# A change to a kernel

A Trainium2 kernel in raw Bass. Each change is traced through the code before it is run; then its result is given, and at the end why.

## The inputs

From the reference program:

~~~python
D_MODEL = 1024
BATCH = 1
SEQ = 2048
DEPTH = 1
CHUNK = 64
ROPE_THETA = 10000.0
A_HEADS = 8
A_KV_HEADS = 2
A_HEAD_DIM = 64
A_WINDOW = 128
A_WINDOW_CHUNKS = A_WINDOW // CHUNK
B_HEADS = 4
B_HEAD_DIM = 64
B_V_DIM = 2 * B_HEAD_DIM
Q_BLOCK = 128
N_GROUPS = 4
EXPERTS_PER_GROUP = 8
N_EXPERTS = N_GROUPS * EXPERTS_PER_GROUP
TOP_K = 2
EXPERT_FF = 512
ALPHA = (2.0 * DEPTH) ** 0.25
BETA = (8.0 * DEPTH) ** -0.25
LN_EPS = 1e-5
RMS_EPS = 1e-5
NEG_INF = -1e30
A_Q_W = A_HEADS * A_HEAD_DIM
A_KV_W = A_KV_HEADS * A_HEAD_DIM
B_QK_W = B_HEADS * 2 * B_HEAD_DIM
B_V_W = B_HEADS * B_V_DIM
GATE_W = 2 * D_MODEL
IN_SIZES = [A_Q_W, A_KV_W, A_KV_W, B_QK_W, B_QK_W, B_V_W, GATE_W]
IN_W = sum(IN_SIZES)
IN_SPLITS = [int(v) for v in np.cumsum(IN_SIZES[:-1])]
kernel_name = 'hybrid_swa_sink_diffattn_hmoe_deepnorm'
_drawn_inputs = setup_inputs
def setup_inputs(seed: int = 0) -> dict:
    key = jax.random.key(seed)
    ks = jax.random.split(key, 24)
    L, D = DEPTH, D_MODEL
    f32 = jnp.float32
    nrm = lambda k, shape, std: (jax.random.normal(k, shape, f32) * std)
    x = jax.random.normal(ks[0], (BATCH, SEQ, D), f32)
    offs = jax.random.randint(ks[1], (BATCH, 1), 0, 1024, dtype=jnp.int32)
    positions = (jnp.arange(SEQ, dtype=jnp.int32)[None, :] + offs).astype(jnp.int32)
    return {
        'x': x,
        'positions': positions,
        'w_in': nrm(ks[2], (L, D, IN_W), D ** -0.5),
        'b_gate': nrm(ks[3], (L, GATE_W), 0.02),
        'sinks': nrm(ks[4], (L, A_HEADS), 0.5),
        'lambda_q1': nrm(ks[5], (L, B_HEAD_DIM), 0.1),
        'lambda_k1': nrm(ks[6], (L, B_HEAD_DIM), 0.1),
        'lambda_q2': nrm(ks[7], (L, B_HEAD_DIM), 0.1),
        'lambda_k2': nrm(ks[8], (L, B_HEAD_DIM), 0.1),
        'subln_g': 1.0 + nrm(ks[9], (L, B_V_DIM), 0.02),
        'w_proj_a': nrm(ks[10], (L, A_Q_W, D), BETA * A_Q_W ** -0.5),
        'w_proj_b': nrm(ks[11], (L, B_V_W, D), BETA * B_V_W ** -0.5),
        'w_out': nrm(ks[12], (L, D, D), BETA * D ** -0.5),
        'ln1_g': 1.0 + nrm(ks[13], (L, D), 0.02),
        'ln1_b': nrm(ks[14], (L, D), 0.02),
        'w_group': nrm(ks[15], (L, D, N_GROUPS), D ** -0.5),
        'b_group': nrm(ks[16], (L, N_GROUPS), 0.01),
        'w_router': nrm(ks[17], (L, D, N_EXPERTS), D ** -0.5),
        'b_router': nrm(ks[18], (L, N_EXPERTS), 0.01),
        'w_gate_up': nrm(ks[19], (L, N_EXPERTS, D, 2 * EXPERT_FF), D ** -0.5),
        'w_down': nrm(ks[20], (L, N_EXPERTS, EXPERT_FF, D), BETA * EXPERT_FF ** -0.5),
        'ln2_g': 1.0 + nrm(ks[21], (L, D), 0.02),
        'ln2_b': nrm(ks[22], (L, D), 0.02),
    }
def setup_inputs(seed=0):
    import zlib
    import numpy as np
    out = dict(_drawn_inputs(seed))
    spreads = {}
    factors = {'b_gate': 8.0,
     'sinks': 200.0,
     'lambda_q1': 176.275,
     'lambda_k1': 3.495,
     'lambda_q2': 4.37,
     'lambda_k2': 5.533,
     'subln_g': 20.618,
     'b_group': 22.554,
     'b_router': 15.597,
     'ln2_g': 20.683,
     'ln2_b': 21.381,
     'w_proj_a': 4.61}
    for name, (base, spread) in spreads.items():
        noise = np.random.default_rng([zlib.crc32(name.encode()), seed]).standard_normal(out[name].shape)
        drawn = base * np.exp(spread * noise) if base else spread * noise
        out[name] = __import__('jax').numpy.asarray(drawn.astype(out[name].dtype))
    for name, factor in factors.items():
        out[name] = (out[name] * factor).astype(out[name].dtype)
    return out
~~~

## The kernel

This version passes the check below. Parts that the changes do not touch are left out, as marked.

~~~python
import math
from contextlib import ExitStack
import numpy as np
import concourse.bass as bass
from concourse import mybir
from concourse.alu_op_type import AluOpType as ALU
F32 = mybir.dt.float32
F32R = mybir.dt.float32r
I32 = mybir.dt.int32
ACT = mybir.ActivationFunctionType
AX = mybir.AxisListType
P = 128
SEQ = 2048
D = 1024
KD = D // P
NT = SEQ // P
CHUNK = 64
HD = 64
HALF = HD // 2
A_HEADS = 8
A_KV = 2
B_HEADS = 4
BV = 128
NG = 4
EPG = 8
NE = NG * EPG
FF = 512
# ... lines 28 to 32 left out
A_Q = A_HEADS * HD
A_K = A_KV * HD
B_QK = B_HEADS * 2 * HD
B_V = B_HEADS * BV
QKV = A_Q + 2 * A_K + 2 * B_QK + B_V
GATE = 2 * D
BANK = 512
GROUPS = [(0, 512, 0), (512, 128, 128), (768, 512, 0), (1280, 512, 0), (1792, 0, 512)]
NPIECE = 2 * B_QK // P
MAXT = (2 * SEQ) // P + NE - 1
class Phase:
    def __init__(self, nc, name):
        self.nc, self.name, self.ctx, self.used = nc, name, ExitStack(), []
# ... lines 46 to 54 left out
    def sb(self, name, shape, dt=F32):
        return self.ctx.enter_context(self.nc.sbuf_tensor(f"{self.name}_{name}", shape, dt))
    def ps(self, name, shape, dt=F32):
        return self.ctx.enter_context(self.nc.psum_tensor(f"{self.name}_{name}", shape, dt))
    def sem(self, name):
        self.used.append(self.nc.alloc_semaphore(f"{self.name}_{name}"))
        return self.used[-1]
    def sems(self, name, n):
        return [self.sem(f"{name}{i}") for i in range(n)]
    def block(self):
        return self.ctx.enter_context(self.nc.Block())
RAW = 4
# ... lines 67 to 73 stand in the diff
        self.w_low = ph.sb("w0_low", [P, KD, BANK], F32R)
# ... lines 75 to 81 stand in the diff
def settled(eng, passed):
    eng.sem_inc(passed, 1)
def f(ap):
    return ap.bitcast(F32)
def constants_phase(nc, ident, identr):
    with Phase(nc, "c") as ph:
# ... lines 88 to 90 left out
        def _(pool):
            nc.gpsimd.memset(ident[:], 0.0).then_inc(zeroed, 1)
# ... lines 93 to 96 left out
def project_phase(nc, x_cols, w_in, positions, inv_freq, sinks, w_hi, w_lo, cos_t, sin_t, nsin_t, ident, xt_hi, xt_lo, qk_hi, qk_lo, v_hi, v_lo, oa,
                  lambdas, chunk0):
    QK = 2
    SLOTS = KD // QK
# ... lines 101 to 108 left out
    with Phase(nc, "j") as ph:
# ... lines 110 to 123 left out
        own = ph.sb("own", [P, 2, 2, A_K], F32R)
        back = ph.sb("back", [P, 2, A_K], F32R)
        th = ph.sb("th", [P, BANK], F32R)
        tl = ph.sb("tl", [P, BANK], F32R)
# ... lines 128 to 133 left out
        w_loaded, w_his, w_los = ph.sems("w_loaded", SLOTS), ph.sem("w_his"), ph.sems("w_los", SLOTS)
        tables_in, table_step, angles, tables = ph.sem("tables_in"), ph.sem("table_step"), ph.sem("angles"), ph.sem("tables")
        pg = [ph.ps(f"pg{j}", [P, BANK]) for j in range(3)]
        pt = [ph.ps(f"pt{j}", [P, BANK]) for j in range(2)]
# ... lines 138 to 145 left out
        stored, last_stored = ph.sem("stored"), ph.sem("last_stored")
        k_kept, sink_in, sink_negated, masked = ph.sem("k_kept"), ph.sem("sink_in"), ph.sem("sink_negated"), ph.sem("masked")
        scores, maxed, summed, exped = ph.sem("scores"), ph.sem("maxed"), ph.sem("summed"), ph.sem("exped")
# ... lines 149 to 202 left out
            def load_w(j, q):
                ks_, cs, raw = part_of(j, q)
                if j:
                    sp.wait_ge(w_los[q], j)
                rows = slice(q * QK * P, (q + 1) * QK * P)
                sp.dma_start(raw, w_in[0, rows, cs].rearrange("(k p) n -> p k n", p=P)).then_inc(w_loaded[q], 16)
# ... lines 209 to 430 left out
            def high_w(j):
                for q in range(SLOTS):
                    ks_, cs, raw = part_of(j, q)
                    act.wait_ge(w_loaded[q], 16 * (j + 1))
                    nc.scalar.activation(high_of(j, ks_), raw, ACT.Copy).then_inc(w_his, 1)
# ... lines 436 to 553 left out
        def _(dve):
# ... lines 555 to 560 left out
            def low_w(j):
                for q in range(SLOTS):
                    ks_, cs, raw = part_of(j, q)
                    dve.wait_ge(w_his, SLOTS * j + q + 1)
                    nc.vector.tensor_tensor(low_of(j, ks_), raw, f(high_of(j, ks_)), ALU.subtract).then_inc(w_los[q], 1)
# ... lines 566 to 750 left out
            over_tables(0, 0, STEPS)
            low_x(0, 0)
# ... lines 753 to 759 stand in the diff
    AHEAD = 3
    groups = [(i * P + P + BANK - 1) // BANK for i in range(NQ)]
    before = [sum(groups[:i]) for i in range(NQ + 1)]
    GB = before[NQ]
    SB = MAPS * GB
# ... lines 765 to 796 left out
    def gates_from(first):
# ... lines 798 to 801 left out
        parts = {place: [] for place in places}
        for u in range(NT):
            own = [place for place in places if unit_of[place] == u]
            own = own[:-1] if len(own) > 2 else own
# ... lines 806 to 814 left out
    ended_at = [[[u for u in range(NT) if place_of[h][u, PASSES - 1][0] == n] for n in range(GB)] for h in range(B_HEADS)]
    ended_in = [[[[u for u in range(NT) if place_of[h][u, PASSES - 1] == (n, half)] for half in range(2)] for n in range(GB)]
                for h in range(B_HEADS)]
    split_at = [max(sum(place_of[h][NT - 1, 3 * k + 2]) for h in range(B_HEADS)) + 1 for k in range(KD)]
    for k in range(RAW, KD):
        split_at[k] = max(split_at[k], split_at[k - RAW] + 2)
# ... lines 821 to 829 stand in the diff
        th = ph.sb("th", [P, 2, BANK], F32R)
        tl = ph.sb("tl", [P, 2, BANK], F32R)
        g_raw = chunk0.raw
        g_wh, g_wl = ph.sb("g_wh", [P, KD, BANK], F32R), ph.sb("g_wl", [P, KD, BANK], F32R)
# ... lines 834 to 841 stand in the diff
        sums = ph.sb("sums", [P, AHEAD + 1, MAPS])
        inv = ph.sb("inv", [P, AHEAD + 1, MAPS])
        coef = ph.sb("coef", [P, AHEAD + 1])
        lam_prod = ph.sb("lam_prod", [P, 2, HD])
# ... lines 846 to 849 left out
        pt = [ph.ps(f"t{j}", [P, BANK]) for j in range(2)]
        po = ph.ps("po", [P, 2 * BV])
        pg = ph.ps("pg", [P, BANK])
        g_raw_in, g_x_in, g_bias_in, g_stored = ph.sems("g_raw_in", RAW), ph.sems("g_x_in", 2), ph.sems("g_bias_in", 2), ph.sems("g_stored", 2)
        g_w_hi, g_w_lo, g_product, g_biased, g_done = (ph.sem(n) for n in ("g_w_hi", "g_w_lo", "g_product", "g_biased", "g_done"))
        g_w_used = ph.sem("g_w_used")
        qk_loaded, v_loaded = ph.sems("qk_loaded", NCH), ph.sems("v_loaded", NCH)
        scores, copied, biased, exped = ph.sem("scores"), ph.sem("copied"), ph.sem("biased"), ph.sem("exped")
        combined, turned, t_hi, t_lo = ph.sem("combined"), ph.sem("turned"), ph.sem("t_hi"), ph.sem("t_lo")
        pv, scaled, added, stored = ph.sem("pv"), ph.sem("scaled"), ph.sem("added"), ph.sems("stored", 2)
# ... lines 860 to 863 left out
        def _(sp):
            def part(src, h, piece, c):
# ... lines 866 to 871 left out
            def load_k(h, c):
                if h:
                    sp.wait_ge(scores, SB * (h - 1) + MAPS * (before[NQ - 1] + c) + MAPS)
                for half in range(2):
                    rows = slice(half * HD, (half + 1) * HD)
# ... lines 877 to 884 left out
            def load_w(h, k):
                if KD * h + k >= RAW:
                    sp.wait_ge(g_w_lo, KD * h + k + 1 - RAW)
                at_w = QKV + h * BANK
                sp.dma_start(g_raw[:, k % RAW, :], w_in[0, k * P:(k + 1) * P, at_w:at_w + BANK]).then_inc(g_raw_in[k % RAW], 16)
# ... lines 890 to 908 left out
            for h in range(B_HEADS):
                for n in range(GB):
                    nxt = h + 1
# ... lines 912 to 922 left out
                    if nxt < B_HEADS:
                        if n in (11, 15, 19, 28):
                            load_q(nxt, (11, 15, 19, 28).index(n))
                        if n == 21:
                            load_bias(nxt)
                            for k in range(RAW):
                                load_w(nxt, k)
                        if n in (25, 29, 33):
                            load_k(nxt, (25, 29, 33).index(n))
                        for k in range(RAW, KD):
                            if n == split_at[k - RAW] + 1:
# ... lines 934 to 939 stand in the diff
                        elif nxt < B_HEADS and u + 2 == NT:
                            load_x(nxt, 0)
                if nxt < B_HEADS:
                    for k in range(RAW, KD):
# ... lines 944 to 949 stand in the diff
        def _(pool):
            def hide(k):
                i = k % NQ
                if k > AHEAD:
                    pool.wait_ge(combined, GB * ((k - AHEAD - 1) // NQ) + before[(k - AHEAD - 1) % NQ + 1])
# ... lines 955 to 958 left out
            for h in range(B_HEADS):
                for i in range(NQ):
                    k = NQ * h + i
                    pool.wait_ge(scaled, k + 1)
                    if k >= 2:
                        pool.wait_ge(stored[i % 2], 16 * (k // 2))
# ... lines 965 to 976 left out
        def _(pe):
# ... lines 978 to 1001 left out
            def gate(h, n, half):
                for u, q in gate_at[h].get((n, half), ()):
                    k, part = q // 3, q % 3
# ... lines 1005 to 1056 left out
        def _(act):
# ... lines 1058 to 1067 left out
            def finish(h, i):
# ... lines 1069 to 1073 left out
                nc.scalar.activation(parts[:, i % 2].rearrange("p s d -> p (s d)"), po[:], ACT.Copy, scale=inv[:, i % (AHEAD + 1), 0:1]).then_inc(scaled, 1)
            def high_w(h, k):
                if h and k < KD - 1:
                    act.wait_ge(g_w_used, (KD - 1) * (h - 1) + k + 1)
                elif h:
                    act.wait_ge(g_product, NT * h)
                if KD * h + k < RAW0:
                    act.wait_ge(chunk0.raw_in, 16 * RAW0)
                else:
                    act.wait_ge(g_raw_in[k % RAW], 16 * (KD // RAW * h + k // RAW + (k % RAW >= RAW0)))
                nc.scalar.activation(g_wh[:, k, :], g_raw[:, k % RAW, :], ACT.Copy).then_inc(g_w_hi, 1)
            def gate_out(h, u):
                t = NT * h + u
                act.wait_ge(g_biased, t + 1)
                nc.scalar.activation(g_out[:, u % 2, :], g_out[:, u % 2, :], ACT.Tanh, scale=0.5).then_inc(g_done, 1)
# ... lines 1089 to 1094 stand in the diff
            nc.scalar.activation(lam_exp[:], lam_sum[:], ACT.Exp).then_inc(lam_ready, 1)
            for h in range(B_HEADS):
                for n, (i, g) in enumerate(steps):
# ... lines 1098 to 1102 left out
                    for k in range(KD):
                        if split_at[k] == n and h + 1 < B_HEADS:
                            high_w(h + 1, k)
                        elif (split_at[k] - GB if h else first_split[k]) == n:
                            high_w(h, k)
                    for more, j, m in exps_in(h, n):
                        if h + more < B_HEADS:
                            exps(h + more, j, m)
                    for u in ended_at[h][n - 1] if n else ():
# ... lines 1112 to 1117 stand in the diff
            for u in range(2):
                act.wait_ge(g_stored[u], 16 * (NT // 2 * B_HEADS - u))
        @block.vector
        def _(dve):
            dve.wait_ge(none_seen, 1)
            def lambda_sums():
                dve.wait_ge(chunk0.lam_in, 64)
                nc.vector.tensor_tensor(lam_prod[:], chunk0.lam[:, 0:4:2, :], chunk0.lam[:, 1:4:2, :], ALU.mult).then_inc(lam_step, 1)
                dve.wait_ge(lam_step, 1)
                nc.vector.reduce_sum(lam_sum[:], lam_prod[:], axis=AX.X).then_inc(lam_step, 1)
            def lambda_of_sums():
                dve.wait_ge(lam_ready, 1)
                nc.vector.tensor_tensor(neg_lam[:], lam_exp[:, 1:2], lam_exp[:, 0:1], ALU.subtract).then_inc(lam_step, 1)
# ... lines 1131 to 1133 left out
            def copies(h, i, g):
                u, ks = i % (AHEAD + 1), keys(i, g)
                for m in range(MAPS):
                    n = SB * h + MAPS * (before[i] + g) + m
                    dve.wait_ge(scores, n + 1)
                    own = ks.stop == (i + 1) * P
                    end = ks.stop - CHUNK if own else ks.stop
# ... lines 1141 to 1172 left out
            def low(h, i, g):
# ... lines 1174 to 1177 left out
                nc.vector.tensor_tensor(tl[:, n % 2, 0:ks.stop - ks.start], pt[n % 2][:, 0:ks.stop - ks.start],
                                        f(th[:, n % 2, 0:ks.stop - ks.start]), ALU.subtract).then_inc(t_lo, 1)
            def low_w(h, k):
                dve.wait_ge(g_w_hi, KD * h + k + 1)
                nc.vector.tensor_tensor(g_wl[:, k, :], g_raw[:, k % RAW, :], f(g_wh[:, k, :]), ALU.subtract).then_inc(g_w_lo, 1)
            def gate_bias(h, u):
                t = NT * h + u
                if u == 0:
                    dve.wait_ge(g_bias_in[h % 2], 16 * (h // 2 + 1))
                dve.wait_ge(g_product, t + 1)
# ... lines 1188 to 1193 stand in the diff
                maximum(0, i)
                bias(0, i)
# ... lines 1196 to 1202 left out
            for h in range(B_HEADS):
                for n, (i, g) in enumerate(steps):
# ... lines 1205 to 1227 left out
                    for block_of in made:
                        copies(*block_of)
# ... lines 1230 to 1250 stand in the diff
        y = ph.sb("y", [P, 2, D])
        gam = ph.sb("gam", [P, D])
        bet = ph.sb("bet", [P, D])
        sg = ph.sb("sg", [P, BV])
# ... lines 1255 to 1259 left out
        wr_hl = ph.sb("wr_hl", [P, KD, 2 * NL], F32R)
        br, fold = ph.sb("br", [P, NL]), ph.sb("fold", [2 * NL, NL])
        pt = ph.ps("pt", [P, D])
# ... lines 1263 to 1266 left out
        oin_in, gt_in, xin_in = ph.sems("oin_in", 2), ph.sems("gt_in", 2), ph.sems("xin_in", 2)
        squared, rooted, normed, rms_step, norm_step = (ph.sem(n) for n in ("squared", "rooted", "normed", "rms_step", "norm_step"))
        ab_turned, ab_hi, ab_lo = ph.sem("ab_turned"), ph.sem("ab_hi"), ph.sem("ab_lo")
# ... lines 1270 to 1273 left out
        out_step, stored = ph.sem("out_step"), ph.sems("stored", 2)
        last_affine = ph.sem("last_affine")
        wr_in, wr_split, fold_step = ph.sem("wr_in"), ph.sem("wr_split"), ph.sem("fold_step")
        raw_in, w_his, w_los = ph.sems("raw_in", 8), ph.sem("w_his"), ph.sem("w_los")
        ph.used.append(tail)
        warmed = ph.sem("warmed")
        landed, r_turned, r_hi, r_lo = ph.sems("landed", 6), ph.sem("r_turned"), ph.sem("r_hi"), ph.sem("r_lo")
        r_product, lt_done, folded, logits = ph.sem("r_product"), ph.sem("lt_done"), ph.sem("folded"), ph.sem("logits")
# ... lines 1282 to 1294 stand in the diff
            return not isinstance(t, int) or 0 <= t < NT
        def over_steps(eng, step):
# ... lines 1297 to 1306 left out
        def _(sp):
            def load_o(t, u):
                sp.dma_start(oin[:, u, 0:A_Q], oa[bass.ts(t, P), :]).then_inc(oin_in[u], 16)
                sp.dma_start(oin[:, u, A_Q:], ob[bass.ts(t, P), :]).then_inc(oin_in[u], 16)
            def load_g(t, u):
                sp.dma_start(gt[:, u, :], gates[bass.ts(t, P), :]).then_inc(gt_in[u], 16)
            def load_x(t, u):
                sp.dma_start(xin[:, u, :], x[0, bass.ts(t, P), :]).then_inc(xin_in[u], 16)
            def step(t, k, u):
                if is_tile(t + 2):
                    sp.wait_ge(ab_turned, t + 1)
                    load_o(t + 2, u)
                if is_tile(t - 1) and is_tile(t + 1):
                    sp.wait_ge(gated_b, t)
                    load_g(t + 1, 1 - u)
                if is_tile(t - 2) and is_tile(t):
                    sp.wait_ge(y_done, t - 1)
# ... lines 1324 to 1346 stand in the diff
                sp.dma_start(wr[:, :, NG:], w_router[0].rearrange("(k p) n -> p k n", p=P)).then_inc(wr_in, 16)
            sp.dma_start(br[:, 0:NG], b_group.to_broadcast([P, NG])).then_inc(wr_in, 16)
            sp.dma_start(br[:, NG:], b_router.to_broadcast([P, NE])).then_inc(wr_in, 16)
            step(1, 0, 1)
            load_x(1, 1)
            for src, dst in ((ln_g, gam), (ln_b, bet)):
# ... lines 1353 to 1363 left out
            def store(t):
# ... lines 1365 to 1369 left out
                sp.dma_start(acc[bass.ts(t, P), :], y[:, t % 2, :]).then_inc(stored[t % 2], 16)
# ... lines 1371 to 1376 left out
            for u in range(2):
                sp.wait_ge(stored[u], 32 * (NT // 2 + 1))
        @block.tensor
        def _(pe):
            def turn(src, done, ks=range(KD)):
                for k in ks:
                    last = nc.tensor.transpose(pt[:, k * P:(k + 1) * P], src[:, k * P:(k + 1) * P], ident[:])
# ... lines 1384 to 1396 stand in the diff
            def turn_row(r):
                buf = turned_in[r % 3]
# ... lines 1399 to 1409 left out
                elif r > 2:
                    pe.wait_ge(r_lo, r - 2)
# ... lines 1412 to 1414 left out
            def logits_of(i):
                w = i % 2
                pe.wait_ge(r_lo, B * i + B)
# ... lines 1418 to 1420 left out
                else:
# ... lines 1422 to 1431 stand in the diff
            def folds(i):
# ... lines 1433 to 1440 left out
            def step(t, k, u):
                first = isinstance(t, int) and t == 0
# ... lines 1443 to 1497 left out
        def _(act):
            for u in range(2):
                act.sem_inc(stored[u], 32)
            def root(t):
                act.wait_ge(squared, t + 1)
# ... lines 1503 to 1512 stand in the diff
                    nc.scalar.activation(mh[:], pt[:], ACT.Copy).then_inc(m_hi, 1)
                if is_tile(t + 1):
                    root(t + 1)
                if isinstance(t, int) and t == 0:
                    for n in range(KA + KB, KA + KB + 4):
                        high_w(n)
# ... lines 1519 to 1526 left out
                if is_tile(t - 2) and not (isinstance(t, int) and t >= NT):
                    act.wait_ge(affine, t - 1)
                    act.dma_start(x1[bass.ts(t - 2, P), :], y[:, u, :]).then_inc(stored[u], 16)
                    act.dma_start(acc[bass.ts(t - 2, P), :], y[:, u, :]).then_inc(stored[u], 16)
                if isinstance(t, int) and t == 1:
                    act.wait_ge(wr_in, 64)
                    nc.scalar.activation(wr_hl[:, :, 0:NL], wr, ACT.Copy).then_inc(wr_split, 1)
                if isinstance(t, int) and t == NT:
                    for r in range(5):
                        high_row(r)
# ... lines 1537 to 1543 stand in the diff
            act.wait_ge(vec_step, 2)
            nc.scalar.activation(sd[:], eps[:], ACT.Sqrt).then_inc(warmed, 1)
# ... lines 1546 to 1558 stand in the diff
            copy_logits(0)
            for i in range(1, NBATCH):
                for r in range(B * i + 2, min(B * i + 6, NT)):
                    high_row(r)
                copy_logits(i)
            for u in range(2):
                act.wait_ge(stored[u], 32 * (NT // 2 + 1))
        @block.gpsimd
        def _(pool):
# ... lines 1568 to 1570 left out
            for half in range(2):
                pool.wait_ge(fold_step, half + 1)
                nc.gpsimd.affine_select(out=fold[:], in_=fold[:], compare_op=ALU.not_equal, fill=1.0, base=-half * NL,
                                        pattern=[[-1, NL]], channel_multiplier=1).then_inc(fold_step, 1)
# ... lines 1575 to 1585 left out
        @block.vector
        def _(dve):
# ... lines 1588 to 1595 stand in the diff
                dve.wait_ge(oin_in[u], 32 * (k + 1))
                nc.vector.tensor_tensor(pb[:, 0:B_V], b, b, ALU.mult).then_inc(rms_step, 1)
                dve.wait_ge(rms_step, 3 * t + 1)
                nc.vector.reduce_sum(ss[:], heads(pb[:, 0:B_V]), axis=AX.X).then_inc(squared, 1)
# ... lines 1600 to 1610 stand in the diff
                nc.vector.tensor_tensor(heads(b), heads(b), ri[:].unsqueeze(2).to_broadcast([P, B_HEADS, BV]), ALU.mult).then_inc(rms_step, 1)
                dve.wait_ge(rms_step, 3 * t + 3)
# ... lines 1613 to 1619 stand in the diff
                dve.wait_ge(stored[u], 32 * (k + 1))
# ... lines 1621 to 1632 left out
                if isinstance(t, int) and t == NT - 1:
                    dve.wait_ge(vec_in, 32)
                    nc.vector.scalar_tensor_tensor(y[:, u, :], y[:, u, :], mv[:, 0:1], gam[:], ALU.subtract, ALU.mult).then_inc(centred, 1)
                    dve.wait_ge(centred, NT)
                    nc.vector.scalar_tensor_tensor(y[:, u, :], y[:, u, :], rs[:], bet[:], ALU.mult, ALU.add).then_inc(last_affine, 1)
                else:
                    nc.vector.tensor_scalar(y[:, u, :], y[:, u, :], mv[:, 0:1], rs[:], ALU.subtract, ALU.mult).then_inc(centred, 1)
# ... lines 1640 to 1647 stand in the diff
            def step(t, k, u):
                if is_tile(t - 1):
                    dve.wait_ge(m_hi, t)
                    nc.vector.tensor_tensor(ml[:], pt[:], f(mh[:]), ALU.subtract).then_inc(m_lo, 1)
# ... lines 1652 to 1666 left out
                if isinstance(t, int) and t == 0:
                    for n in range(KA + KB + 4, len(w_slices)):
                        low_w(n)
                if isinstance(t, int) and t == 1:
                    dve.wait_ge(wr_split, 1)
                    nc.vector.tensor_tensor(wr_hl[:, :, NL:], wr, f(wr_hl[:, :, 0:NL]), ALU.subtract).then_inc(wr_split, 1)
                if isinstance(t, int) and t == NT:
# ... lines 1674 to 1684 stand in the diff
                low_row(r)
            for i in range(1, NBATCH):
                for r in range(B * i + 2, min(B * i + 6, NT)):
# ... lines 1688 to 1690 left out
def route_phase(nc, lg, bounds, idx, weight, x1_pad, raw, load_raw):
    SLOTS = MAXT + 1
    with Phase(nc, "r") as ph:
        values = ph.sb("values", [P, 2, NT, 3, SLOTS], F32R)
        rows = ph.sb("rows", [P, 2, NT, P], F32R)
# ... lines 1696 to 1712 left out
        both, upto = ph.sb("both", [P, NE, NT], F32R), ph.sb("upto", [P, NE, NT], F32R)
        same = ph.sb("same", [P, NE, NT])
        place = ph.sb("place", [P, NT, NE])
        cnt, cnt_f, tiles, first, ones32 = ph.sb("cnt", [P, NE], I32), *(ph.sb(n, [P, NE]) for n in ("cnt_f", "tiles", "first", "ones32"))
# ... lines 1717 to 1870 left out
def expert_phase(nc, ident, x1, idx, weight, bounds, raw, load_raw, acc, ln_g, ln_b, out):
    EARLY = 4
# ... lines 1873 to 1877 left out
    HP = FF // PIECES
    HX = D // 2
# ... lines 1880 to 1893 left out
        py, px = ph.ps("py", [P, D]), ph.ps("px", [P, D])
# ... lines 1895 to 1897 left out
        w_hi, w_lo = ph.sem("w_hi"), ph.sem("w_lo")
# ... lines 1899 to 2194 left out
def program(nc, a, out, phases=99):
    def dram(name, shape):
        return nc.dram_tensor(name, shape, F32, kind="Internal").ap()
    xt_hi, xt_lo = dram("xt_hi", (NT, P, D)), dram("xt_lo", (NT, P, D))
    qk_hi, qk_lo = dram("qk_hi", (NPIECE, P, SEQ)), dram("qk_lo", (NPIECE, P, SEQ))
    v_hi, v_lo = dram("v_hi", (NT, P, B_V)), dram("v_lo", (NT, P, B_V))
    gates = dram("gates", (SEQ, GATE))
    with ExitStack() as ctx:
        ident = ctx.enter_context(nc.sbuf_tensor("ident", [P, P], F32))
        constants_phase(nc, ident, None)
# ... lines 2205 to 2224 stand in the diff
        def load_raw(sp, raw, e, s):
            src, k = (a["w_gate_up"], s) if s < KD else (a["w_down"], s - KD)
            return sp.dma_start(raw[:, s, :], src[0, bass.ds(e, 1), k * P:(k + 1) * P, :].rearrange("a p n -> p (a n)"))
        with Phase(nc, "rw") as ph:
            raw = ph.sb("raw", [P, KD + FF // P, D])
            route_phase(nc, lg, bounds, idx, weight, x1[SEQ:, :], raw, load_raw)
# ... lines 2231 to 2252 left out
~~~

## The check

Each version is built for the chip and then run in the instruction-level simulator with its race detector on. The run must end, and the outputs must be finite and agree with the reference within bounds. A version can fail by a data race, a semaphore race, a deadlock, NaN or inf, wrong values, a read of memory that it has not written, or a refusal by the build. The simulator fills memory that was never written with NaN and refuses most reads of bytes that still belong to an earlier tile. The race detector takes semaphore waits and drains, with what follows from them, as order. Queue order serves between TensorE's matmuls and transposes, except in the row-tile case below; on another engine it does not order a compute instruction's write after an earlier compute instruction's read, whatever the distance. It also counts as data races, when nothing orders them, two engines on one PSUM bank and 32-partition quadrant, reads included; two matmuls from different row tiles of one tiling mode into one bank and quadrant; and two Pool instructions in which different Q7 cores both read or both write the same 16 partitions, the cores being counted from each operand's start partition. A wait on an engine's compute instruction covers its earlier compute instructions. Most reads of SBUF or PSUM bytes last written under another tensor's name are refused, padding included.

## Change 1, to the kernel above

~~~diff
--- before.py
+++ after.py
@@ -67,7 +67,7 @@
 RAW0 = 2
 O_STORES = 16 * 4
 class Chunk0:
-    def __init__(self, ph):
+    def __init__(self, ph, lam):
         self.w = ph.sb("w0", [P, KD, BANK], F32R)
         self.q, self.kh, self.kl = (self.w[:, n:n + 2, :] for n in (0, 2, 4))
         self.v = self.w[:, 6:8, :].rearrange("p a (b s n) -> p (a b) s n", s=2, n=BV)
@@ -75,7 +75,7 @@
         self.xh, self.xl = (self.w_low[:, n:n + 4, :].rearrange("p (u a) n -> p u (a n)", u=2) for n in (0, 4))
         self.rows = ph.sb("rows", [P, 2, D])
         self.raw = self.rows[:].rearrange("p u (a n) -> p (u a) n", n=BANK)
-        self.lam = ph.sb("lam_in", [P, 4, HD])
+        self.lam = lam
         self.qk_in, self.v_in, self.lam_in = ph.sem("qk_in"), ph.sem("v_in"), ph.sem("lam_in")
         self.x_in, self.raw_in = ph.sem("x_in"), ph.sem("raw_in")
         self.o_left = ph.sem("o_left")
@@ -753,7 +753,8 @@
             low_w(0)
             low_w(1)
             over_tiles(dve, tile)
-def diff_attention_phase(nc, w_in, b_gate, xt_hi, xt_lo, gates, ident, qk_hi, qk_lo, v_hi, v_lo, ob, chunk0, tail):
+LEAD = A_Q // P
+def diff_attention_phase(nc, w_in, b_gate, xt_hi, xt_lo, gates, ident, qk_hi, qk_lo, v_hi, v_lo, oa, ob, chunk0, lead, lead_w, tail):
     MAPS = 2
     NQ = SEQ // P
     NCH = SEQ // BANK
@@ -821,9 +822,10 @@
     first_split = [0, 0, 1, 1, 1, 1, 2, 2]
     assert split_at == sorted(split_at) and max(split_at) <= GB + 1
     with Phase(nc, "b") as ph:
-        qs = [chunk0.q] + [ph.sb(f"q{c}", [P, MAPS, BANK], F32R) for c in range(1, NCH)]
-        kh = [chunk0.kh] + [ph.sb(f"kh{c}", [P, MAPS, BANK], F32R) for c in range(1, NCH)]
-        kl = [chunk0.kl] + [ph.sb(f"kl{c}", [P, MAPS, BANK], F32R) for c in range(1, NCH)]
+        chunk_at = [lead[:, n, :].rearrange("p (m n) -> p m n", m=MAPS) for n in range(3 * (NCH - 1))]
+        qs, kh, kl = ([own] + chunk_at[n * (NCH - 1):(n + 1) * (NCH - 1)] for n, own in enumerate((chunk0.q, chunk0.kh, chunk0.kl)))
+        LEAD_LOAD, LEAD_SPLIT = {before[NQ - 3]: (0, 1), before[NQ - 3] + 4: (2, 3)}, {before[NQ - 3] + n: s for s, n in enumerate((2, 3, 6, 7))}
+        lead_in, lead_hi, lead_lo, lead_o = ph.sems("lead_in", 2), ph.sem("lead_hi"), ph.sem("lead_lo"), ph.sem("lead_o")
         vhl = [chunk0.v] + [ph.sb(f"v{c}", [P, BANK // P, 2, BV], F32R) for c in range(1, NCH)]
         sc = [ph.sb(f"sc{u}", [P, MAPS, (NQ - AHEAD + u) * P]) for u in range(AHEAD + 1)]
         at = ph.sb("at", [P, 2, BANK])
@@ -834,8 +836,8 @@
         g_xh, g_xl = chunk0.xh, chunk0.xl
         g_bias = ph.sb("g_bias", [P, 2, BANK])
         g_out = ph.sb("g_out", [P, 2, BANK])
+        o = ph.sb("o", [P, 2, BV])
         parts = ph.sb("parts", [P, 2, 2, BV])
-        o = ph.sb("o", [P, 2, BV])
         mx = ph.sb("mx", [P, AHEAD + 1, MAPS, 1 + NCH])
         mall = ph.sb("mall", [P, AHEAD + 1, MAPS])
         nb = ph.sb("nb", [P, AHEAD + 1, MAPS])
@@ -934,6 +936,17 @@
                                 load_w(nxt, k)
                         if n in (37, 39):
                             load_v(nxt, (37, 39).index(n))
+                    if nxt == B_HEADS:
+                        for s in LEAD_LOAD.get(n, ()):
+                            sp.wait_ge(g_w_lo, KD * B_HEADS)
+                            if s >= 2:
+                                sp.wait_ge(lead_lo, s - 1)
+                            sp.dma_start(chunk0.rows[:, s % 2, :], lead_w[0, s * P:(s + 1) * P, :]).then_inc(lead_in[s % 2], 16)
+                        if n == GB - 2:
+                            sp.wait_ge(lead_lo, LEAD - 1)
+                            sp.wait_ge(stored[0], 16 * (NQ // 2 * (B_HEADS - 1) + 1))
+                            sp.dma_start(chunk0.rows[:, 0, 0:A_Q], oa[0:P, :]).then_inc(lead_o, 16)
+                            sp.dma_start(chunk0.rows[:, 0, A_Q:], ob[0:P, :]).then_inc(lead_o, 16)
                     for u in ended_at[h][n]:
                         if u + 2 < NT:
                             load_x(h, u + 2)
@@ -944,6 +957,7 @@
                         if split_at[k - RAW] + 1 >= GB:
                             load_w(nxt, k)
                     load_x(nxt, 1)
+            sp.wait_ge(lead_o, 32)
             sp.wait_ge(added, NQ * B_HEADS)
             sp.dma_start(ob[SEQ - P:, B_V - BV:], o[:, (NQ - 1) % 2, :]).then_inc(tail, 16)
         @block.gpsimd
@@ -1089,6 +1103,10 @@
                 act.wait_ge(g_done, t + 1)
                 act.dma_start(gates[u * P:(u + 1) * P, h * BANK:(h + 1) * BANK], g_out[:, u % 2, :]).then_inc(
                     tail if t == NT * B_HEADS - 1 else g_stored[u % 2], 16)
+            def high_lead(s):
+                act.wait_ge(lead_in[s % 2], 16 * (s // 2 + 1))
+                act.wait_ge(scores, SB * B_HEADS)
+                nc.scalar.activation(lead[:, s, :], chunk0.rows[:, s % 2, :], ACT.Copy).then_inc(lead_hi, 1)
             for m in range(MAPS):
                 exps(0, 0, m)
             act.wait_ge(lam_step, 2)
@@ -1112,6 +1130,8 @@
                         gate_out(h, u)
                     for u in ended_at[h - 1][GB - 1] if n == 0 and h else ():
                         gate_out(h - 1, u)
+                    if h == B_HEADS - 1 and n in LEAD_SPLIT:
+                        high_lead(LEAD_SPLIT[n])
             finish(B_HEADS - 1, NQ - 1)
             for u in ended_at[B_HEADS - 1][GB - 1]:
                 gate_out(B_HEADS - 1, u)
@@ -1188,6 +1208,9 @@
                 if t >= 2:
                     dve.wait_ge(g_stored[u % 2], 16 * (t // 2))
                 nc.vector.tensor_tensor(g_out[:, u % 2, :], pg[:], g_bias[:, h % 2, :], ALU.add).then_inc(g_biased, 1)
+            def low_lead(s):
+                dve.wait_ge(lead_hi, s + 1)
+                nc.vector.tensor_tensor(lead[:, LEAD + s, :], chunk0.rows[:, s % 2, :], f(lead[:, s, :]), ALU.subtract).then_inc(lead_lo, 1)
             for i in range(AHEAD):
                 for g in range(groups[i]):
                     copies(0, i, g)
@@ -1230,21 +1253,25 @@
                     ready = [(hh, j) for hh, j, c in made if c == groups[j] - 1]
                     for u in ended_in[h][n][0]:
                         gate_bias(h, u)
+                    if h == B_HEADS - 1 and n in LEAD_SPLIT:
+                        low_lead(LEAD_SPLIT[n])
             for u in ended_in[B_HEADS - 1][GB - 1][1]:
                 gate_bias(B_HEADS - 1, u)
-def merge_phase(nc, ident, tail, w_slices, oa, ob, gates, x, subln_g, ln_g, ln_b, x1, acc, w_group, b_group, w_router, b_router, lg):
+def merge_phase(nc, ident, chunk0, lead, tail, w_slices, oa, ob, gates, x, subln_g, ln_g, ln_b, x1, acc, w_group, b_group, w_router, b_router, lg):
     KA, KB = A_Q // P, B_V // P
     NL = NG + NE
     B = BANK // P
     NBATCH = NT // B
     FROM_DRAM = NT - 2
     with Phase(nc, "m") as ph:
-        w_hi = ph.sb("w_hi", [P, len(w_slices), D], F32R)
-        w_lo = ph.sb("w_lo", [P, len(w_slices), D], F32R)
+        out_hi, out_lo = ph.sb("w_hi", [P, KD, D], F32R), ph.sb("w_lo", [P, KD, D], F32R)
+        kept_hi, kept_lo = (w[:].rearrange("p a b -> p (a b)").rearrange("p (k n) -> p k n", n=D) for w in (chunk0.w, chunk0.w_low))
+        w_hi = [lead[:, n, :] for n in range(LEAD)] + [kept_hi[:, n, :] for n in range(KB)] + [out_hi[:, n, :] for n in range(KD)]
+        w_lo = [lead[:, LEAD + n, :] for n in range(LEAD)] + [kept_lo[:, n, :] for n in range(KB)] + [out_lo[:, n, :] for n in range(KD)]
         gt = ph.sb("gt", [P, 2, GATE])
         xin = ph.sb("xin", [P, 2, D])
-        oin = ph.sb("oin", [P, 2, A_Q + B_V])
-        abh, abl = ph.sb("abh", [P, D], F32R), ph.sb("abl", [P, D], F32R)
+        oin = chunk0.rows
+        abh, abl = lead[:, 2 * LEAD, :], ph.sb("abl", [P, D], F32R)
         mh, ml = ph.sb("mh", [P, D], F32R), ph.sb("ml", [P, D], F32R)
         pa = ph.sb("pa", [P, D])
         pb = ph.sb("pb", [P, D])
@@ -1282,13 +1309,15 @@
         block = ph.block()
         raw = [xin[:, 0, :], xin[:, 1, :], y[:, 0, :], y[:, 1, :], gam[:], bet[:], gt[:, 1, 0:D], gt[:, 1, D:]]
         RS = len(raw) - 2
-        slot_of = [n if n < len(raw) else (n - len(raw)) % RS for n in range(len(w_slices))]
-        use_of = [slot_of[:n].count(slot_of[n]) for n in range(len(w_slices))]
-        user_before = [max((m for m in range(n) if slot_of[m] == slot_of[n]), default=-1) for n in range(len(w_slices))]
+        later = range(LEAD, len(w_slices))
+        slot_of = {n: n - LEAD if n - LEAD < len(raw) else (n - LEAD - len(raw)) % RS for n in later}
+        use_of = {n: sum(slot_of[m] == slot_of[n] for m in later if m < n) for n in later}
+        user_before = {n: max((m for m in later if m < n and slot_of[m] == slot_of[n]), default=None) for n in later}
         wr = y[:, 1, 0:KD * NL].rearrange("p (k n) -> p k n", n=NL)
         land = [oin[:, 0, :], oin[:, 1, :], gt[:, 0, 0:D], gt[:, 0, D:], gt[:, 1, 0:D], gt[:, 1, D:]]
         turned_in = [psa, psb, pt]
-        th, tl = (w[:, 0:2 * B, :].rearrange("p k n -> p (k n)").rearrange("p (a c n) -> p a c n", a=2, c=KD) for w in (w_hi, w_lo))
+        th, tl = ([part.rearrange("p k n -> p (k n)").rearrange("p (c n) -> p c n", c=KD) for part in parts]
+                  for parts in ((lead[:, 0:LEAD, :], kept_hi), (lead[:, LEAD:2 * LEAD, :], kept_lo)))
         lt = pa[0:2 * NL, :].rearrange("p (a n) -> p a n", a=2)
         plt, pl = psw[0:2 * NL, 0:BANK], psw[:, BANK:BANK + B * NL].rearrange("p (v n) -> p v n", v=B)
         def is_tile(t):
@@ -1324,23 +1353,24 @@
                     load_x(t, u)
             def load_w(n):
                 w, k = w_slices[n]
-                if user_before[n] >= 0:
-                    sp.wait_ge(w_los, user_before[n] + 1)
+                if user_before[n] is not None:
+                    sp.wait_ge(w_los, user_before[n] - LEAD + 1)
                 sp.dma_start(raw[slot_of[n]], w[0, k * P:(k + 1) * P, :]).then_inc(raw_in[slot_of[n]], 16)
-            load_o(0, 0)
-            load_w(0)
+            sp.sem_inc(oin_in[0], 32)
+            load_w(LEAD)
             sp.dma_start(sg[:], subln_g.to_broadcast([P, BV])).then_inc(sg_in, 16)
             sp.wait_ge(tail, 32)
-            for n in range(1, KA + KB):
+            load_w(LEAD + 1)
+            load_g(0, 0)
+            for n in range(LEAD + 2, KA + KB):
                 load_w(n)
             load_o(1, 1)
-            load_g(0, 0)
             for n in range(KA + KB, len(w_slices)):
                 load_w(n)
             sp.wait_ge(w_los, len(raw))
             load_g(1, 1)
             step(0, 0, 0)
-            sp.wait_ge(w_los, len(w_slices))
+            sp.wait_ge(w_los, len(later))
             load_x(0, 0)
             with nc.allow_non_contiguous_dma("short rows of the router's weights"):
                 sp.dma_start(wr[:, :, 0:NG], w_group[0].rearrange("(k p) n -> p k n", p=P)).then_inc(wr_in, 16)
@@ -1384,13 +1414,13 @@
                 last.then_inc(done, 1)
             def part(out, hi, lo, ks, w0, first, end, split=False):
                 for k in ks:
-                    if split:
-                        pe.wait_ge(w_los, w0 + k + 1)
+                    if split and w0 + k >= LEAD:
+                        pe.wait_ge(w_los, w0 + k - LEAD + 1)
                     for j in range(D // BANK):
                         js, at, kw = slice(j * BANK, (j + 1) * BANK), slice(k * P, (k + 1) * P), w0 + k
-                        nc.tensor.matmul(out[:, js], hi[:, at], w_hi[:, kw, js], start=(k == first), stop=False)
-                        nc.tensor.matmul(out[:, js], lo[:, at], w_hi[:, kw, js], start=False, stop=False)
-                        last = nc.tensor.matmul(out[:, js], hi[:, at], w_lo[:, kw, js], start=False, stop=(k == end))
+                        nc.tensor.matmul(out[:, js], hi[:, at], w_hi[kw][:, js], start=(k == first), stop=False)
+                        nc.tensor.matmul(out[:, js], lo[:, at], w_hi[kw][:, js], start=False, stop=False)
+                        last = nc.tensor.matmul(out[:, js], hi[:, at], w_lo[kw][:, js], start=False, stop=(k == end))
                 return last
             def product(out, hi, lo, ks, w0, done, split=False):
                 part(out, hi, lo, ks, w0, ks[0], ks[-1], split).then_inc(done, 1)
@@ -1422,10 +1452,10 @@
                     pe.wait_ge(lt_done, i)
                 for c in range(KD):
                     def high():
-                        return nc.tensor.matmul(plt, wr_hl[:, c, :], th[:, w, c, :], start=(c == 0), stop=(c == KD - 1))
+                        return nc.tensor.matmul(plt, wr_hl[:, c, :], th[w][:, c, :], start=(c == 0), stop=(c == KD - 1))
                     if c == 0:
                         high()
-                    nc.tensor.matmul(plt[0:NL, :], wr_hl[:, c, 0:NL], tl[:, w, c, :], start=False, stop=False)
+                    nc.tensor.matmul(plt[0:NL, :], wr_hl[:, c, 0:NL], tl[w][:, c, :], start=False, stop=False)
                     if c:
                         last = high()
                 last.then_inc(r_product, 1)
@@ -1503,10 +1533,10 @@
                 nc.scalar.activation(rt[:], ss[:], ACT.Sqrt, bias=eps[:], scale=1.0 / BV).then_inc(rooted, 1)
             def high_w(n):
                 act.wait_ge(raw_in[slot_of[n]], 16 * (use_of[n] + 1))
-                nc.scalar.activation(w_hi[:, n, :], raw[slot_of[n]], ACT.Copy).then_inc(w_his, 1)
+                nc.scalar.activation(w_hi[n], raw[slot_of[n]], ACT.Copy).then_inc(w_his, 1)
             def high_ab(t):
                 act.wait_ge(ab_turned, t + 1)
-                nc.scalar.activation(abh[:], pt[:], ACT.Copy).then_inc(ab_hi, 1)
+                nc.scalar.activation(abh, pt[:], ACT.Copy).then_inc(ab_hi, 1)
             def step(t, k, u):
                 if is_tile(t - 1):
                     act.wait_ge(m_turned, t)
@@ -1537,7 +1567,7 @@
             def high_row(r):
                 act.wait_ge(r_turned, r + 1)
                 i, at = r // B, slice(r % B * P, (r % B + 1) * P)
-                nc.scalar.activation(th[:, i % 2, :, at], turned_in[r % 3][:].rearrange("p (c n) -> p c n", c=KD), ACT.Copy).then_inc(r_hi, 1)
+                nc.scalar.activation(th[i % 2][:, :, at], turned_in[r % 3][:].rearrange("p (c n) -> p c n", c=KD), ACT.Copy).then_inc(r_hi, 1)
             def copy_logits(i):
                 act.wait_ge(r_product, i + 1)
                 nc.scalar.activation(lt[:, i % 2, :], plt, ACT.Copy).then_inc(lt_done, 1)
@@ -1546,13 +1576,11 @@
             act.wait_ge(warmed, 1)
             act.wait_ge(first_turned, 1)
             nc.scalar.activation(abh[:, 0:A_Q], pt[:, 0:A_Q], ACT.Copy).then_inc(first_hi, 1)
-            high_w(0)
             root(0)
-            for n in range(1, KA):
-                high_w(n)
+            high_w(KA)
             act.wait_ge(ab_turned, 1)
             nc.scalar.activation(abh[:, A_Q:], pt[:, A_Q:], ACT.Copy).then_inc(ab_hi, 1)
-            for n in range(KA, KA + KB):
+            for n in range(KA + 1, KA + KB):
                 high_w(n)
             over_steps(act, step)
             high_row(5)
@@ -1588,8 +1616,8 @@
             def heads(ap):
                 return ap.rearrange("p (h d) -> p h d", h=B_HEADS)
             def low_w(n):
-                dve.wait_ge(w_his, n + 1)
-                nc.vector.tensor_tensor(w_lo[:, n, :], raw[slot_of[n]], f(w_hi[:, n, :]), ALU.subtract).then_inc(w_los, 1)
+                dve.wait_ge(w_his, n - LEAD + 1)
+                nc.vector.tensor_tensor(w_lo[n], raw[slot_of[n]], f(w_hi[n]), ALU.subtract).then_inc(w_los, 1)
             def rms(t, k, u):
                 b = oin[:, u, A_Q:]
                 first = isinstance(t, int) and t == 0
@@ -1600,11 +1628,9 @@
                 if first:
                     dve.wait_ge(first_hi, 1)
                     nc.vector.tensor_tensor(abl[:, 0:A_Q], pt[:, 0:A_Q], f(abh[:, 0:A_Q]), ALU.subtract).then_inc(first_lo, 1)
-                    low_w(0)
                     dve.wait_ge(sg_in, 16)
                     nc.vector.tensor_scalar(sg[:], sg[:], 1.0 - LAM_INIT, None, ALU.mult).then_inc(sg_scaled, 1)
                     dve.wait_ge(sg_scaled, 1)
-                    low_w(1)
                 dve.wait_ge(rooted, t + 1)
                 nc.vector.reciprocal(ri[:], rt[:]).then_inc(rms_step, 1)
                 dve.wait_ge(rms_step, 3 * t + 2)
@@ -1613,7 +1639,7 @@
                 nc.vector.tensor_tensor(heads(b), heads(b), sg[:].unsqueeze(1).to_broadcast([P, B_HEADS, BV]), ALU.mult).then_inc(normed, 1)
             def low_ab(t):
                 dve.wait_ge(ab_hi, t + 1)
-                nc.vector.tensor_tensor(abl[:], pt[:], f(abh[:]), ALU.subtract).then_inc(ab_lo, 1)
+                nc.vector.tensor_tensor(abl[:], pt[:], f(abh), ALU.subtract).then_inc(ab_lo, 1)
             def norm(t, k, u):
                 dve.wait_ge(w_done, t + 1)
                 dve.wait_ge(xin_in[u], 16 * (k + 1))
@@ -1640,8 +1666,8 @@
             def low_row(r):
                 dve.wait_ge(r_hi, r + 1)
                 i, at = r // B, slice(r % B * P, (r % B + 1) * P)
-                nc.vector.tensor_tensor(tl[:, i % 2, :, at], turned_in[r % 3][:].rearrange("p (c n) -> p c n", c=KD),
-                                        f(th[:, i % 2, :, at]), ALU.subtract).then_inc(r_lo, 1)
+                nc.vector.tensor_tensor(tl[i % 2][:, :, at], turned_in[r % 3][:].rearrange("p (c n) -> p c n", c=KD),
+                                        f(th[i % 2][:, :, at]), ALU.subtract).then_inc(r_lo, 1)
             def read_logits(i):
                 dve.wait_ge(folded, i + 1)
                 nc.vector.tensor_tensor(lg[:, B * i:B * (i + 1), :], pl, br[:].unsqueeze(1).to_broadcast([P, B, NL]), ALU.add).then_inc(logits, 1)
@@ -1674,11 +1700,10 @@
                     for r in range(3):
                         low_row(r)
             rms(0, 0, 0)
-            for n in range(2, KA):
-                low_w(n)
+            low_w(KA)
             dve.wait_ge(ab_hi, 1)
             nc.vector.tensor_tensor(abl[:, A_Q:], pt[:, A_Q:], f(abh[:, A_Q:]), ALU.subtract).then_inc(ab_lo, 1)
-            for n in range(KA, KA + KB):
+            for n in range(KA + 1, KA + KB):
                 low_w(n)
             over_steps(dve, step)
             for r in range(B, B + 2):
@@ -2205,20 +2230,21 @@
         lambdas = [a["lambda_q1"], a["lambda_k1"], a["lambda_q2"], a["lambda_k2"]]
         oa, ob = dram("oa", (SEQ, A_Q)), dram("ob", (SEQ, B_V))
         tail = nc.alloc_semaphore("tail")
+        lg = ctx.enter_context(nc.sbuf_tensor("lg", [P, NT, NG + NE], F32))
         with Phase(nc, "jb") as both:
-            chunk0 = Chunk0(both)
+            chunk0 = Chunk0(both, lg[:].rearrange("p t n -> p (t n)")[:, 0:4 * HD].rearrange("p (n d) -> p n d", d=HD))
             with Phase(nc, "qkv") as ph:
                 w_hi = ph.sb("w_hi", [P, KD, QKV - BANK], F32R)
                 w_lo = ph.sb("w_lo", [P, KD, QKV - BANK], F32R)
                 cos_t, sin_t, nsin_t = (ph.sb(n, [P, NT, HALF]) for n in ("cos", "sin", "nsin"))
                 project_phase(nc, a["x_cols"], a["w_in"], a["positions"], a["inv_freq"], a["sinks"], w_hi, w_lo, cos_t, sin_t, nsin_t, ident, xt_hi, xt_lo, qk_hi, qk_lo, v_hi, v_lo, oa,
                               lambdas, chunk0)
-            diff_attention_phase(nc, a["w_in"], a["b_gate"], xt_hi, xt_lo, gates, ident, qk_hi, qk_lo, v_hi, v_lo, ob, chunk0, tail)
-        x1, acc = dram("x1", (SEQ + P, D)), dram("acc", (SEQ + P, D))
-        lg = ctx.enter_context(nc.sbuf_tensor("lg", [P, NT, NG + NE], F32))
-        w_slices = [(a[w], k) for w in ("w_proj_a", "w_proj_b", "w_out") for k in range(a[w].shape[1] // P)]
-        merge_phase(nc, ident, tail, w_slices, oa, ob, gates, a["x"], a["subln_g"], a["ln1_g"], a["ln1_b"], x1, acc,
-                    a["w_group"], a["b_group"], a["w_router"], a["b_router"], lg)
+            lead = both.sb("lead", [P, 2 * LEAD + 1, D], F32R)
+            diff_attention_phase(nc, a["w_in"], a["b_gate"], xt_hi, xt_lo, gates, ident, qk_hi, qk_lo, v_hi, v_lo, oa, ob, chunk0, lead, a["w_proj_a"], tail)
+            x1, acc = dram("x1", (SEQ + P, D)), dram("acc", (SEQ + P, D))
+            w_slices = [(a[w], k) for w in ("w_proj_a", "w_proj_b", "w_out") for k in range(a[w].shape[1] // P)]
+            merge_phase(nc, ident, chunk0, lead, tail, w_slices, oa, ob, gates, a["x"], a["subln_g"], a["ln1_g"], a["ln1_b"], x1, acc,
+                        a["w_group"], a["b_group"], a["w_router"], a["b_router"], lg)
         bounds = ctx.enter_context(nc.sbuf_tensor("bounds", [P, NE + 1], I32))
         idx = ctx.enter_context(nc.sbuf_tensor("idx", [P, MAXT + 1], I32))
         weight = ctx.enter_context(nc.sbuf_tensor("weight", [P, MAXT + 1], F32))
~~~

### Trace

**Step 1. The hunks in order.**
- `Chunk0` takes `lam`; the 1 KiB tensor `lam_in` goes.
- `LEAD = A_Q // P` = 4. The attention phase gains `oa`, `lead`, `lead_w`.
- `qs`, `kh`, `kl` chunks 1..3 become views of `lead`. Tables `LEAD_LOAD`, `LEAD_SPLIT` and semaphores `lead_in` (2), `lead_hi`, `lead_lo`, `lead_o` appear.
- `o` is allocated before `parts`.
- SP loads four `w_proj_a` slices into `chunk0.rows`, then tile 0 of `oa` and `ob`; it waits `lead_o` at the end.
- ACT gains `high_lead`, DVE `low_lead`, both writing `lead`.
- Merge: `w_hi`/`w_lo` become lists over `lead`, `chunk0.w`, `chunk0.w_low` and new tensors; `oin` is `chunk0.rows`; `abh` is `lead[:, 8, :]`.
- Slot tables start at `LEAD`; `th`/`tl` become lists; SP's first loads change order; counts on `w_los`/`w_his` shift by 4; slices 0..3 lose their splits.
- Program: `lg` is allocated early and lends bytes to `lam`; merge moves inside `both`.

**Step 2. `lam` in `lg`.** `lg` is 16·36 = 576 floats; `[:, 0:4 * HD]` takes 256 and folds to [P, 4, 64]. The loads and `lambda_sums` use the same tensor `lg`. Merge writes `lg` only in `read_logits`, a phase later. The shape of every use (`[:, 0:4:2, :]`) still fits.

**Step 3. Views of `lead`.** `chunk_at` has 9 views of [P, 2, 512]: q takes 0..2, kh 3..5, kl 6..8. `lead` has 2·4+1 = 9 rows of 1024. All nine exist and are disjoint.

**Step 4. Step numbers.** Groups are 1, 2, 3, 4, four rows each, so `GB` = 40 and `before[13]` = 4+8+12+4 = 28. `LEAD_LOAD` = {28: (0,1), 32: (2,3)}; `LEAD_SPLIT` = {30:0, 31:1, 34:2, 35:3}. The last load is at n = 38.

**Step 5. Do the loads overwrite gate weights still being split?** `chunk0.rows` is also `g_raw`. SP waits `g_w_lo` at 32, all 4·8 low splits. Each `low_w` waited on `g_w_hi`, so ACT's reads of `g_raw` are covered too. For s = 2, `wait_ge(lead_lo, 1)`, and for s = 3, 2: the earlier user of the slot has been read by ACT and by DVE. `lead_in[0]` passes 16, then 32, and the second DMA starts only after ACT's first wait. No ambiguous count remains.

**Step 6. Does `high_lead` overwrite q or k in use?** ACT waits `scores` at 80·4 = 320, the total of all score pieces. Rows 0..3 were q1..q3 and kh1. DVE writes 4..7 (kh2, kh3, kl1, kl2) after `lead_hi`, which follows ACT's wait, so the order reaches PE through it. K and Q loads for the next head stop at `nxt < B_HEADS`. The copy writes F32R from SBUF, and the subtract has two SBUF inputs starting on partition 0; both are legal.

**Step 7. Can it hang?** Copies run three rows ahead, so row 15's scores belong near row 12, steps 24..27, before step 30. SP reaches n = 28 after waits tied to earlier units. At n = 32 it waits for DVE's step 31; the x loads behind that wait serve units after one that ended at step 32. ACT's gate output at a step concerns units ended at n-1. The exact order inside some steps is left out, but no printed line needs a later step.

**Step 8. Tile 0 of `oa`/`ob`.** At n = 38, `lead_lo` ≥ 3 frees `rows[:, 0]`, last used by s = 2. `stored[0]` ≥ 16·(8·3+1) = 400: block k = 48 is the 25th even block, head 3's row 0. Pool waits for each earlier store of that parity before the next, so 400 identifies it. Both DMAs share `lead_o`, but the wait is the full 32, which the Trainium skill's DMA page accepts as landed. Which `oa` stores may be pending under `o_left` is left out; they cannot be judged here.

**Step 9. Stores in flight across the phase end.** `tail` covers reads of `g_out` slot 1 and `o` slot 1. From the shared base, phase b is: v 0–12 KiB, `sc` 12–70, `at` 70–74, `th`/`tl` 74–82, `g_wh`/`g_wl` 82–114, `g_bias` 114–118, `g_out` 118–122, `o` 122–123, `parts` 123–125. Merge is: weights 0–64, `gt` 64–80, `xin` 80–88, `abl` to 92, `mh`, `ml`, `pa`, `pb` to 108, `y` 108–116, `gam` 116–120, `bet` 120–124, `sg` at 124. Before `wait_ge(tail, 32)` only slot 0 (`xin`) and `sg` are loaded; `sg` falls on `parts`. The swap of `o` and `parts` makes that hold. `gam` and `bet` load later.

**Step 10. Space.** Phase b in bytes: ident and `lg` 2816, chunk0 40960, `lead` 36864, v 12288, `sc` 59392, `at`+`th`+`tl` 12288, gate weights 32768, bias and output 8192, `o`+`parts` 3072, small ones about 816: 209456 of about 212,800. Four unseen lines share about 3,400, where `lam_sum`, `lam_exp` and `neg_lam` are small. Merge swaps 131072+8192+4096 for 40960+36864+65536, both 143360, so it does not grow. The projection phase grows by 1280 and its total cannot be formed.

**Step 11. Merge slots and counts.** n = 4..11 take slots 0..7 and n = 12..15 slots 0..3; n = 12 waits `w_los` 1, which is slice 4. `wait_ge(w_los, 8)` means slice 11, the user of slot 7, so `load_g(1, 1)` is safe. It now needs splits of step 0, but the passing order already needed all splits before `load_x(0, 0)`. `len(later)` = 12 is the final count. DVE's `low_w(4)` needs ACT's `high_w(4)`, behind `root(0)`, whose `squared` DVE raised earlier.

**Step 12. Removed waits.** PE skips `w_los` for slices 0..3; their bytes were written in the previous phase, before its block ended. `abl[:, 0:A_Q]` was once also covered by those waits; `first_lo` is still raised for it, and its waiter is left out. `oin_in[0]` gets `sem_inc` 32, matching the first reader's 32·(0+1), and the next load waits on `ab_turned`.

**Step 13. `th`, `tl`, `abh`.** `th[0]` is lead 0..3 and `th[1]` is `kept_hi`; `tl` takes lead 4..7 and `kept_lo`. That is the old halving, slices 0..3 and 4..7, as [P, 8, 512]. `abh` at row 8 touches neither. `kept_*` is written by slices 4..7 before it is read, under chunk0's own names.

**Step 14. Weighing.** No printed line gives a fault. The riskiest access is the write over q and k in `lead`, closed by `act.wait_ge(scores, SB * B_HEADS)`. What remains is the unseen space in the projection phase, `first_lo`'s waiter and the pending `oa` stores. The forecast is a pass.

Verdict before the run: it passes the check (chance of passing: 82 in 100).

### Result

The version passed the check.

## Why change 1 passed

A near version read memory that it had not written, or went out of bounds:

~~~text
RuntimeError: Attempt to read data for sbuf tensor b_o (id: 55) accessed memory that's potentially conflicting with
  - m_eps (line 56, 
~~~

From that version to this one:

~~~diff
--- before.py
+++ after.py
@@ -837,6 +837,6 @@
         g_bias = ph.sb("g_bias", [P, 2, BANK])
         g_out = ph.sb("g_out", [P, 2, BANK])
+        o = ph.sb("o", [P, 2, BV])
         parts = ph.sb("parts", [P, 2, 2, BV])
-        o = ph.sb("o", [P, 2, BV])
         mx = ph.sb("mx", [P, AHEAD + 1, MAPS, 1 + NCH])
         mall = ph.sb("mall", [P, AHEAD + 1, MAPS])
~~~

The fragile place is the last store of phase b. SP issues `sp.dma_start(ob[SEQ - P:, B_V - BV:], o[:, (NQ - 1) % 2, :]).then_inc(tail, 16)`, and the first printed wait on its end is `sp.wait_ge(tail, 32)` in merge. Until then no merge write may touch slot 1 of `o`.

Counted in allocation order from the end of `lead`, merge's `bet` fills 120–124 KiB, `sg` 124–124.5, and `eps` comes in the left-out lines after it. With `o` first, `o` is 122–123, under `bet`, which is loaded only after the `tail` wait; `parts` is 123–125, and no pending DMA reads it.

In the near version `parts` is 122–124 and `o` 124–125. Slot 1 is then 124.5–125, just behind `sg`, where an early `eps` can fall. The message says so: a read of `b_o` met `m_eps`. The reader is likely that last store; the message does not name it.

The kernel before also had `o` last. There, by the same count, `o` ended at byte 207360, and `sg` began at 207616, so placement protected it. The deciding rule, no read of bytes another tensor has taken, comes from the stated check and the message.

On a chip. No chip run of this version is shown, and a pass in the simulator leaves that open.

The trace in hindsight. The forecast was right. Step 9 decided it: it laid both phases out from the shared base and saw that the order of `o` and `parts` matters. Step 9 has a gap: it considers only what SP loads before the `tail` wait, "slot 0 (`xin`) and `sg`", and omits `eps`, the tensor the near run met. `sg` would have fallen on slot 0 of `o` (124–124.5 KiB), not on slot 1, the pending one. Step 10's sum recounts to 209456. Steps 7, 8, 10 and 12 left doubts on unprinted lines: step order, pending `oa` stores, space, and the waiter of `first_lo`. The pass settles those for the simulator.

To carry over. When a change moves a phase onto a new base while an earlier phase's DMA is still in flight, lay both phases out in bytes and check every early write of the later one, small constants such as `eps` included, against the DMA's source.
